# A change to a kernel

A Trainium2 kernel in Tile for eight cores. Each change is traced through the code before it is run; then its result is given, and at the end why.

## The inputs

From the reference program:

~~~python
D_MODEL = 1024
BATCH = 1
SEQ = 2048
DEPTH = 1
M_HEADS = 4
M_DH = D_MODEL // 8
M_W = M_HEADS * M_DH
M_CHUNK = 64
CONV_K = 4
F_HEADS = 8
F_DH = D_MODEL // 16
F_W = F_HEADS * F_DH
Q_BLOCK = 128
D_MIX = M_W + F_W
EPS = 1e-6
SPLITS = (M_W, M_W, M_W, M_W, M_W, M_HEADS, M_HEADS,
          F_W, F_W, F_W, F_W, F_HEADS)
SPLIT_IDX = [int(s) for s in np.cumsum(SPLITS)[:-1]]
D_IN = int(sum(SPLITS))
kernel_name = "hymba_mlstm_fox_adaln_layer"
_drawn_inputs = setup_float32
def setup_float32(seed: int = 0) -> dict:
    key = jax.random.key(0)
    ks = jax.random.split(key, 16)
    f32 = jnp.float32
    x = jax.random.normal(ks[0], (BATCH, SEQ, D_MODEL), f32)
    c = jax.random.normal(ks[1], (BATCH, D_MODEL), f32)
    norm_g = 1.0 + 0.02 * jax.random.normal(ks[2], (DEPTH, D_MODEL), f32)
    w_ada = 0.5 * D_MODEL ** -0.5 * jax.random.normal(ks[3], (DEPTH, D_MODEL, 3 * D_MODEL), f32)
    b_ada = 0.02 * jax.random.normal(ks[4], (DEPTH, 3 * D_MODEL), f32)
    w_in = D_MODEL ** -0.5 * jax.random.normal(ks[5], (DEPTH, D_MODEL, D_IN), f32)
    conv_w = CONV_K ** -0.5 * jax.random.normal(ks[6], (DEPTH, CONV_K, 2 * M_W), f32)
    conv_b = 0.01 * jax.random.normal(ks[7], (DEPTH, 2 * M_W), f32)
    b_igate = 0.1 * jax.random.normal(ks[8], (DEPTH, M_HEADS), f32)
    b_fgate_m = (jnp.linspace(3.0, 6.0, M_HEADS, dtype=f32)[None, :]
                 + 0.1 * jax.random.normal(ks[9], (DEPTH, M_HEADS), f32))
    mlstm_norm_g = 1.0 + 0.02 * jax.random.normal(ks[10], (DEPTH, M_W), f32)
    b_fgate_f = (jnp.linspace(1.0, 5.0, F_HEADS, dtype=f32)[None, :]
                 + 0.1 * jax.random.normal(ks[11], (DEPTH, F_HEADS), f32))
    fox_qnorm_g = 1.0 + 0.02 * jax.random.normal(ks[12], (DEPTH, F_DH), f32)
    fox_knorm_g = 1.0 + 0.02 * jax.random.normal(ks[13], (DEPTH, F_DH), f32)
    w_out = D_MIX ** -0.5 * jax.random.normal(ks[14], (DEPTH, D_MIX, D_MODEL), f32)
    return {"x": x, "c": c, "norm_g": norm_g, "w_ada": w_ada, "b_ada": b_ada,
            "w_in": w_in, "conv_w": conv_w, "conv_b": conv_b, "b_igate": b_igate,
            "b_fgate_m": b_fgate_m, "mlstm_norm_g": mlstm_norm_g, "b_fgate_f": b_fgate_f,
            "fox_qnorm_g": fox_qnorm_g, "fox_knorm_g": fox_knorm_g, "w_out": w_out}
def setup_float32(seed=0):
    import zlib
    import numpy as np
    out = dict(_drawn_inputs(seed))
    spreads = {}
    factors = {'norm_g': 6.396,
     'b_ada': 2.937,
     'conv_b': 64.0,
     'b_igate': 64.0,
     'mlstm_norm_g': 29.023,
     'fox_qnorm_g': 8.0,
     'fox_knorm_g': 8.0}
    for name, (base, spread) in spreads.items():
        noise = np.random.default_rng([zlib.crc32(name.encode()), seed]).standard_normal(out[name].shape)
        drawn = base * np.exp(spread * noise) if base else spread * noise
        out[name] = __import__('jax').numpy.asarray(drawn.astype(out[name].dtype))
    for name, factor in factors.items():
        out[name] = (out[name] * factor).astype(out[name].dtype)
    return out
def setup_inputs():
    return {k: jnp.asarray(v).astype(jnp.bfloat16) for k, v in setup_float32(0).items()}
~~~

## The kernel

This version passes the check below. Parts that the changes do not touch are left out, as marked.

~~~python
import math
import concourse.bass as bass
from concourse import mybir
ACT = mybir.ActivationFunctionType
ALU = mybir.AluOpType
AX = mybir.AxisListType
BF = mybir.dt.bfloat16
F32 = mybir.dt.float32
P = 128
PAD = 4
GROUPS = [list(range(8))]
NEG = -1.0e30
EPS = 1e-6
LNS = math.log(1.0 / math.sqrt(128.0))
# ... lines 15 to 17 left out
def kernel(tc, ins, outs):
# ... lines 19 to 21 left out
    par = pid % 2
    hd = pid // 2
    V, S, G, T = nc.vector, nc.scalar, nc.gpsimd, nc.tensor
    from contextlib import ExitStack
    with ExitStack() as es:
        sb = es.enter_context(tc.sbuf_pool(name="sb", bufs=1))
        big = es.enter_context(tc.sbuf_pool(name="big", bufs=1))
        w1 = es.enter_context(tc.sbuf_pool(name="w1", bufs=1))
        xhp = es.enter_context(tc.sbuf_pool(name="xhp", bufs=2))
        q2p = es.enter_context(tc.sbuf_pool(name="q2p", bufs=16))
        wk = es.enter_context(tc.sbuf_pool(name="wk", bufs=2))
        ps = es.enter_context(tc.psum_pool(name="ps", bufs=2))
        ps1 = es.enter_context(tc.psum_pool(name="ps1", bufs=1))
        def mm_tile(name="mm"):
            return ps.tile([P, 512], F32, tag="mm", name=name)
        def s_tile(dt=F32, name="S"):
            return ps.tile([P, 2048 if dt == BF else 1024], dt, tag="S", name=name)
        def tp_tile(dt, name="tp"):
            return ps1.tile([P, 1024 if dt == BF else 512], dt, tag="tp", name=name)
        dinfo = mybir.DependencyInfo(mybir.DependencyClass.Sync, mybir.DependencyReason.DATA)
        rows = sb.tile([32, P], BF, name="rows")
        crows = sb.tile([16, P], BF, name="crows")
        wa = w1.tile([P, 8, 384], BF, tag="wa", name="wa")
# ... lines 45 to 51 stand in the diff
        gq = sb.tile([P, 64], BF, name="gq")
        gk = sb.tile([P, 64], BF, name="gk")
        gm_ = sb.tile([P, P], BF, name="gm_")
        gbb = sb.tile([P, 3], BF, name="gbb")
        gb = sb.tile([P, 3], F32, name="gb")
        xs = sb.tile([P, 4, 512], BF, name="xs")
        win = ins["w_in"][0].rearrange("(k p) c -> p k c", p=P)
        for h in range(2):
            nc.sync.dma_start(out=xo[:, h, :], in_=ins["x"][0, bass.ds(pid * 128 + 1024 * h, 128), :])
# ... lines 61 to 64 left out
        for s in range(4):
            nc.sync.dma_start(out=wf[:, :, 64 * s:64 * s + 64], in_=win[:, :, bass.ds(pid * 64 + 2568 + 512 * s, 64)])
        nc.sync.dma_start(out=wf[:, :, 256:257], in_=win[:, :, bass.ds(pid + 4616, 1)])
        nc.sync.dma_start(out=wf[:, :, 257:265], in_=win[:, :, 2560:2568])
        nc.sync.dma_start(out=gq[:], in_=ins["fox_qnorm_g"][0:1, :].broadcast_to([P, 64]))
        nc.sync.dma_start(out=gk[:], in_=ins["fox_knorm_g"][0:1, :].broadcast_to([P, 64]))
        for q in range(2):
            nc.sync.dma_start(out=crows[4 * q:4 * q + 4, :], in_=ins["conv_w"][0, :, bass.ds(hd * 128 + 512 * q, 128)])
            nc.sync.dma_start(out=crows[8 + q:9 + q, :], in_=ins["conv_b"][0:1, bass.ds(hd * 128 + 512 * q, 128)])
        nc.sync.dma_start(out=gbb[:, 0:1], in_=ins["b_fgate_f"][0:1, bass.ds(pid, 1)].broadcast_to([P, 1]))
        nc.sync.dma_start(out=gbb[:, 1:2], in_=ins["b_igate"][0:1, bass.ds(hd, 1)].broadcast_to([P, 1]))
        nc.sync.dma_start(out=gbb[:, 2:3], in_=ins["b_fgate_m"][0:1, bass.ds(hd, 1)].broadcast_to([P, 1]))
# ... lines 77 to 81 left out
        def mid_loads(dep):
            ld = after(dep)
            for s in range(2):
                ld(wqk[:, :, 128 * s:128 * s + 128], win[:, :, bass.ds(hd * 128 + 512 * s, 128)])
        def late_loads(dep):
            ld = after(dep)
            for s, o in enumerate((1024, 1536, 2048)):
                ld(wm[:, :, 128 * s:128 * s + 128], win[:, :, bass.ds(hd * 128 + o, 128)])
# ... lines 90 to 95 left out
        idf = sb.tile([P, P], F32, name="idf")
# ... lines 97 to 105 left out
        flag = sb.tile([P, 1], F32, name="flag")
        V.memset(ones[:], 1.0)
        V.memset(idf[:], 0.0)
        G.affine_select(out=idf[:], in_=idf[:], compare_op=ALU.not_equal, fill=1.0, base=0,
                        pattern=[[-1, P]], channel_multiplier=1)
# ... lines 111 to 130 left out
        def late(d, dep):
            tc.add_manual_dep(d.ins, dep.ins.name, dinfo, reason="not before it is needed")
# ... lines 133 to 141 left out
        def prep_c(h):
            tp = s_tile(BF, "tpx")
# ... lines 144 to 167 left out
        def bias_rows(c0, w, n, dst, na=2):
# ... lines 169 to 172 left out
        with tc.manual_schedule(engines={mybir.EngineType.PE, mybir.EngineType.Activation, mybir.EngineType.DVE}):
            V.tensor_copy(idb[:], idf[:])
            tp = tp_tile(BF)
# ... lines 176 to 190 left out
            tp = tp_tile(BF)
# ... lines 192 to 210 left out
            bfc = S.copy(Bf[:], bp[:, 0:265])
        more_constants()
        gqk = sb.tile([P, 64], F32, name="gqk")
        qa = sb.tile([P, 16, P], BF, name="qa")
        ka = w1.tile([P, 16, P], BF, tag="B", name="ka")
        late(G.memset(qa[:], 0.0), pows[1])
        late(G.memset(ka[:], 0.0), pows[1])
        G.memset(qa[:, :, 64:67], 1.0)
        G.memset(ka[:, :, 67:68], 1.0)
# ... lines 220 to 222 left out
        late(V.scalar_tensor_tensor(gqk[:], gq[:], 0.125, gk[:], ALU.mult, ALU.mult), bfc)
        def group_a(gi):
            u = us[gi]
            g4 = slice(gi * 4, gi * 4 + 4)
            if gi < 3:
                G.tensor_copy(ug[:, g4, 0:9], u[:, :, 256:265])
            sq = w1.tile([P, 4, P], F32, tag="Dm", name="sq")
            S.activation(sq[:], u[:, :, 0:128], ACT.Square)
            kg = wk.tile([P, 4, 64], F32, tag="kg", name="kg")
            G.tensor_tensor(kg[:], u[:, :, 64:128], gqk[:].unsqueeze(1).broadcast_to([P, 4, 64]), ALU.mult)
            rs = wk.tile([P, 8], F32, tag="rs", name="rs")
            V.tensor_reduce(rs[:], sq[:].rearrange("p r (a d) -> p (r a) d", a=2), AX.X, ALU.add)
            V.tensor_scalar(rs[:], rs[:], 1.0 / 64, EPS, ALU.mult, ALU.add)
            G.tensor_tensor(rs[:], rs[:], mhalf[:, 0:8], ALU.pow)
            G.tensor_copy(va[:, g4, 0:64], u[:, :, 128:192])
            tz = wk.tile([P, 4, 64], F32, tag="tz", name="tz")
            S.activation(tz[:], u[:, :, 192:256], ACT.Tanh, scale=0.5)
            V.scalar_tensor_tensor(sz[:, g4, :], tz[:], 1.0, u[:, :, 192:256], ALU.add, ALU.mult)
            return kg, rs
        def group_b(gi, kr):
            u = us[gi]
            g4 = slice(gi * 4, gi * 4 + 4)
            kg, rs = kr
            rsv = rs[:].rearrange("p (r a) -> p r a", a=2)
            V.tensor_tensor(qa[:, g4, 0:64], u[:, :, 0:64], rsv[:, :, 0:1].broadcast_to([P, 4, 64]), ALU.mult)
# ... lines 248 to 261 stand in the diff
        V.memset(ex[:], 0.0)
        cum = sb.tile([P, 2, 16], F32, name="cum")
        nf = sb.tile([P, 16], F32, name="nf")
        nf2 = sb.tile([P, 16], F32, name="nf2")
        def fox_pair(rt):
            pa = s_tile()
            for a in range(2):
                for k in range(8):
                    T.matmul(pa[:, a * 512:a * 512 + 265], hraw[:, (rt + a) // 8, (rt + a) % 8, k * P:(k + 1) * P],
                             wfs[:, k, 0:265], start=(k == 0), stop=(k == 7))
            if rt // 4 not in us:
                us[rt // 4] = wk.tile([P, 4, 266], F32, tag="u", name="u")
            V.tensor_tensor(us[rt // 4][:, rt % 4:rt % 4 + 2, 0:265],
                            pa[:].rearrange("p (a b) -> p a b", a=2)[:, :, 0:265],
                            Bf[:].unsqueeze(1).broadcast_to([P, 2, 265]), ALU.add)
        qkT = [None, None]
        wh = sb.tile([P, 10], F32, name="wh")
        dg = sb.tile([P, 8, P], BF, name="dg")
        bq = sb.tile([P, 2], F32, name="bq")
        bqf = sb.tile([P, 2], F32, name="bqf")
        Bm = sb.tile([P, 384], F32, name="Bm")
        bhl = sb.tile([2, 256], BF, name="bhl")
        bl2 = sb.tile([2, 2, 256], BF, name="bl2")
        ones2 = sb.tile([2, P], BF, name="ones2")
        def qk_fold():
            bp = ps1.tile([P, 512], F32, tag="O", name="bq_ps")
            for q in range(2):
                for k in range(8):
                    T.matmul(bp[:, 2 * q:2 * q + 2], wqk[:, k, q * P:(q + 1) * P], shb[:, k, :],
                             start=(k == 0), stop=(k == 7))
            V.tensor_reduce(bq[:], bp[:, 0:4].rearrange("p (a b) -> p a b", a=2), AX.X, ALU.add)
            V.tensor_scalar(bqf[:], bq[:], flag[:], None, ALU.mult)
        to = sb.tile([P, 8, P], F32, name="to")
        vm = sb.tile([P, 8, 132], BF, name="vm")
        gz = w1.tile([P, 8, P], F32, tag="wa", name="gz")
        gmh = sb.tile([P, P], F32, name="gmh")
        kn_ = sb.tile([P, 8, P], BF, name="kn_")
        V.memset(vm[:, :, 128:129], 1.0)
        V.memset(ones2[:], 1.0)
        uTs = [None, None]
        def own(r, k):
            return hown[:, r, k * P:(k + 1) * P]
        def qk_proj(q):
# ... lines 305 to 325 stand in the diff
            qkT[q] = qk_
            pend_ = []
            for h in range(2):
                pc = mm_tile()
                for t in range(4):
                    b0 = PAD - 3 + t + h * 512
                    T.matmul(pc[:], dg[:, 4 * q + t, :], uT[:, b0:b0 + 512], start=(t == 0), stop=(t == 3))
                    yield 0.26
                th = xhp.tile([P, 512], F32, tag="xh", name="th")
                S.activation(th[:], pc[:], ACT.Tanh, scale=0.5, bias=wh[:, 8 + q:9 + q])
                sv = wk.tile([P, 512], F32, tag="junk", name="sv")
                S.activation(sv[:], pc[:], ACT.Identity, scale=0.5, bias=wh[:, 8 + q:9 + q])
                pend_.append((h, th, sv))
            for h, th, sv in pend_:
                V.scalar_tensor_tensor(qk_[:, h * 512:(h + 1) * 512], th[:], 1.0, sv[:], ALU.add, ALU.mult)
        def v_proj():
            pa = s_tile()
            for r in range(8):
# ... lines 344 to 370 stand in the diff
        mv = sb.tile([P, 8, 2], F32, name="mv")
        hs = w1.tile([P, 8, P], F32, tag="wf", name="hs")
# ... lines 373 to 388 stand in the diff
                G.tensor_tensor(vwe[:, h4, 0:129], vm[:, h4, 0:129], we[:, h4].unsqueeze(2).broadcast_to([P, 4, 129]),
                                ALU.mult)
        ceb = sb.tile([P, 130], BF, name="ceb")
        V.memset(ceb[:, 129:130], 0.0)
        def end_mm():
            ce = ps1.tile([P, 512], F32, tag="O", name="ce")
            for j in range(8):
                T.matmul(ce[:, 0:129], kn_[:, j, :], vwe[:, j, 0:129], start=(j == 0), stop=(j == 7))
            V.tensor_copy(ceb[:, 0:129], ce[:, 0:129])
            cea = sb.tile([P, 8, 130], BF, name="cea")
            with tc.collective(replica_groups=GROUPS, shared_outs=[cea[:]], sems=1, stream="m") as cc:
                n0 = cc.remote_dma_broadcast_einops(cea[:], ceb[:], remote_sem=cc.sems[0], repeat="R p f -> S p R f")
                cc.wait_inc(cc.sems[0], n0, acquire=[cea[:]])
            return cea
        def vws_part():
            G.tensor_tensor(vws[:, :, 0:129], vm[:, 0:7, 0:129], wsj[:, 0:7].unsqueeze(2).broadcast_to([P, 7, 129]),
                            ALU.mult)
        def mlstm_prep(h4):
            mb = mm_tile()
# ... lines 408 to 431 stand in the diff
            for jj in range(4):
                cs = slice((j4 * 4 + jj) * P, (j4 * 4 + jj + 1) * P)
                T.matmul(sp[:, jj * P:(jj + 1) * P], kmT[:, cs], qT[:, cs], start=True, stop=True)
                yield 0.07
            s4 = slice(j4 * 4, j4 * 4 + 4)
            V.tensor_tensor(sts[:, s4, :], Wt[:, s4, :], sp[:].rearrange("p (a b) -> p a b", a=4), ALU.mult)
        def mlstm_c0(cea):
            V.tensor_scalar(C[:], cea[:, bass.ds(hd * 2, 1), 0:129].rearrange("p a b -> p (a b)"), flag[:], None, ALU.mult)
# ... lines 440 to 456 stand in the diff
            V.bn_stats(bs[:], hs[:, j, :])
            V.bn_aggr(mv[:, j, :], bs[:])
            V.scalar_tensor_tensor(hs[:, j, :], hs[:, j, :], mv[:, j, 0:1], gz[:, j, :], ALU.subtract, ALU.mult)
        def m4(z):
            c4 = slice(z * 4, z * 4 + 4)
            V.scalar_tensor_tensor(dn[:, c4], nms[:, c4, 128], -1.0, em[:, c4], ALU.mult, ALU.max)
            V.tensor_tensor(dn[:, c4], dn[:, c4], nms[:, c4, 128], ALU.max)
            rc = sb.tile([P, 4], F32, name=f"rc{z}")
            V.reciprocal(rc[:], dn[:, c4])
            V.tensor_scalar(rc[:], rc[:], 0.5, None, ALU.mult)
            vv = sb.tile([P, 4], F32, name=f"vv{z}")
            V.tensor_tensor(vv[:], mv[:, c4, 1], rc[:], ALU.mult)
            V.tensor_tensor(vv[:], vv[:], rc[:], ALU.mult)
            V.tensor_scalar(vv[:], vv[:], EPS, None, ALU.add)
            G.tensor_tensor(vv[:], vv[:], mhalf[:, 0:4], ALU.pow)
            return rc, vv
        def m5(z, rv):
            rc, vv = rv
            V.tensor_tensor(vv[:], vv[:], rc[:], ALU.mult)
            for jj in range(4):
                jz = z * 4 + jj
                G.tensor_tensor(ym[z][:, 2 * jj:2 * jj + 2, :],
                                hs[:, jz, :].unsqueeze(1).broadcast_to([P, 2, P]),
                                vv[:, jj:jj + 1].unsqueeze(2).broadcast_to([P, 2, P]), ALU.mult)
# ... lines 481 to 488 left out
        def do_max(i):
            n = (i + 1) * P
            npair = 1 if n <= 1024 else 2
            res = qa[:, i, 67:68]
            if i == 0:
                sp_ = s_tile()
                T.matmul(sp_[:, 0:P], q1[:, 0:P], kT[:, 0:P], start=True, stop=False)
                T.matmul(sp_[:, 0:P], idb[:], maskS[:], start=False, stop=True)
                V.tensor_reduce(res, sp_[:, 0:P], AX.X, ALU.max, negate=True)
                yield 0.3
                return
            w = n // (2 * npair)
            mx = wk.tile([P, 2], F32, tag="mx", name="mx")
            for pr in range(npair):
                sp_ = s_tile()
                for h in range(2):
                    c0 = (2 * pr + h) * w
                    last = c0 + w == n
                    T.matmul(sp_[:, h * 512:h * 512 + w], q1[:, i * P:(i + 1) * P], kT[:, c0:c0 + w],
                             start=True, stop=not last)
                    if last:
                        T.matmul(sp_[:, h * 512 + w - P:h * 512 + w], idb[:], maskS[:], start=False, stop=True)
                V.tensor_reduce(res if npair == 1 else mx[:, pr:pr + 1],
                                sp_[:].rearrange("p (a b) -> p a b", a=2)[:, :, 0:w], AX.XY, ALU.max,
                                negate=(npair == 1))
                yield w / 480.0
            if npair == 2:
                V.tensor_reduce(res, mx[:], AX.X, ALU.max, negate=True)
        def do_q2(i):
            tq = tp_tile(BF)
            T.transpose(tq[:, 0:P], qa[:, i, :], idb[:])
            q2 = q2p.tile([P, P], BF, tag="q2", name="q2")
            S.copy(q2[:], tq[:, 0:P])
            q2s[i] = q2
# ... lines 523 to 526 left out
        def do_att(i):
# ... lines 528 to 532 left out
            for g in range(ngr):
                lo, hi = edges[g], edges[g + 1]
                st_ = s_tile()
                for jj in range(hi - lo):
                    j = lo + jj
                    T.matmul(st_[:, jj * P:(jj + 1) * P], kT[:, j * P:(j + 1) * P], q2[:],
                             start=True, stop=(j != i))
                    if j == i:
                        T.matmul(st_[:, jj * P:(jj + 1) * P], idb[:], maskT[:], start=False, stop=True)
                pt = wk.tile([P, 1024], BF, tag="pt", name="pt")
                S.activation(pt[:, 0:(hi - lo) * P], st_[:, 0:(hi - lo) * P], ACT.Exp)
                flush()
                def pv(lo=lo, hi=hi, pt=pt):
                    if lo == 0:
                        o_box.append(ps1.tile([P, 512], F32, tag="O", name="O"))
# ... lines 548 to 551 left out
                    if hi == nb:
                        rd = wk.tile([P, 1], F32, tag="rd", name="rd")
                        V.reciprocal(rd[:], o_[:, 64:65])
                        t = i % 4
                        V.scalar_tensor_tensor(yf[i // 4][:, 2 * t:2 * t + 2, :],
                                               o_[:, 0:64].unsqueeze(1).broadcast_to([P, 2, 64]), rd[:],
                                               sz[:, i, :].unsqueeze(1).broadcast_to([P, 2, 64]), ALU.mult, ALU.mult)
                pend.append(pv)
                yield 0.3 + 0.1 * (hi - lo)
# ... lines 561 to 563 left out
                                                    rearrange="R p S f -> S p R f")
                cc.wait_inc(cc.sems[0], n0, acquire=[yfr[q][:]])
        yT2 = w1.tile([P, 2, 8, P], BF, tag="xT", name="yT2")
        yTs = [yT2[:, 0], yT2[:, 1]]
        def finish_a(q):
            tp_ = tp_tile(BF)
# ... lines 570 to 576 stand in the diff
            for h in range(4):
                T.transpose(tp_[:, h * P:(h + 1) * P], yfr[q][:, 2 * h:2 * h + 2, :].rearrange("p a b -> p (a b)"),
                            idb[:])
# ... lines 580 to 586 stand in the diff
            V.tensor_tensor(ob[:], xs[:, q, :], po[:], ALU.add)
            if q == 0:
                obrs.append(big.tile([P, 4, 8, 512], BF, tag="big", name="obr"))
            obr = obrs[0][:, q]
            with tc.collective(replica_groups=GROUPS, shared_outs=[obr], sems=1, stream="o") as cc:
                n0 = cc.remote_dma_broadcast_einops(obr, ob[:], remote_sem=cc.sems[0], repeat="R p f -> S p R f")
# ... lines 593 to 596 left out
        queue = []
        def fill(t):
            while t > 0 and queue:
                try:
                    t -= next(queue[0])
                except StopIteration:
                    queue.pop(0)
        def drain():
            fill(1e9)
        with tc.manual_schedule(engines=engs):
            krs = {}
            for rt in range(0, 16, 2):
                fox_pair(rt)
                if rt % 4 == 2 and rt < 14:
                    krs[rt // 4] = group_a(rt // 4)
                if rt in (4, 8, 12):
                    group_b(rt // 4 - 1, krs[rt // 4 - 1])
                if rt == 4:
                    tp = tp_tile(BF)
                    T.transpose(tp[:, 0:10], crows[0:10, :], idb[0:10, 0:10])
                    S.copy(wh[:, 0:8], tp[:, 0:8])
# ... lines 618 to 623 stand in the diff
                        S.activation(wqk[:, k, :], wqk[:, k, :], ACT.Copy, scale=av[:, k:k + 1])
            bpm = ps1.tile([P, 512], F32, tag="O", name="bpm")
            bias_rows(0, wm, 384, bpm, 1)
            V.tensor_copy(ug[:, 12:16, 0:9], us[3][:, :, 256:265])
            for c, o in enumerate((slice(0, 1), bass.ds(hd + 1, 1), bass.ds(hd + 5, 1))):
                V.tensor_scalar(gt[:, c, :], ug[:, :, o].rearrange("p r o -> p (r o)"), gb[:, c:c + 1], None, ALU.add)
            gf = gt[:, 0:3:2, :]
            ab = sb.tile([P, 2, 16], F32, name="ab")
            V.scalar_tensor_tensor(ab[:], gf, -1.0, gf, ALU.mult, ALU.max)
            krs[3] = group_a(3)
            S.activation(ab[:], ab[:], ACT.Exp, scale=-1.0)
            S.activation(ab[:], ab[:], ACT.Ln, bias=1.0)
            S.copy(Bm[:], bpm[:, 0:384])
            for k in range(0, 8, 2):
                V.tensor_scalar(wm[:, k + 1, :], wm[:, k + 1, :], av[:, k + 1:k + 2], None, ALU.mult)
                if k == 2:
                    lf = sb.tile([P, 2, 16], F32, name="lf")
                    V.scalar_tensor_tensor(lf[:], gf, 0.0, ab[:], ALU.min, ALU.subtract)
                S.activation(wm[:, k, :], wm[:, k, :], ACT.Copy, scale=av[:, k:k + 1])
            queue.append(qk_proj(1))
            fill(2.2)
# ... lines 645 to 649 left out
            for a in range(2):
                V.tensor_tensor_scan(ex[:, a, 1:17], ones[:, 0:16], tot[:, 32 + 16 * a:48 + 16 * a], 0.0, ALU.mult, ALU.add)
            V.tensor_add(cum[:], tot[:, 0:32].rearrange("p (a b) -> p a b", a=2), ex[:, :, 0:16])
            B_, I_ = cum[:, 1, :], gt[:, 1, :]
            gmn = sb.tile([P, 16], F32, name="gmn")
            V.tensor_tensor(gmn[:], I_, B_, ALU.subtract)
            V.tensor_scalar(nf[:], cum[:, 0, :], -1.0, None, ALU.mult)
            G.tensor_copy(bhl[:], Bm[0:2, 128:384])
            G.tensor_tensor(bl2[:, 0, :], Bm[0:2, 128:384], bhl[:], ALU.subtract)
            G.tensor_scalar(bl2[:, 1, :], bl2[:, 0, :], idf[0:2, 1:2], None, ALU.mult)
            G.tensor_scalar(bhl[:], bhl[:], idf[0:2, 0:1], None, ALU.mult)
            G.tensor_tensor(bl2[:, 0, :], bhl[:], bl2[:, 1, :], ALU.add)
            G.tensor_copy(bl2[:, 1, :], bl2[:, 0, :])
            group_b(3, krs[3])
            V.tensor_copy(ka[:, :, 64], nf[:])
            V.tensor_tensor(nf2[:], nf[:], ka[:, :, 64], ALU.subtract)
# ... lines 666 to 672 stand in the diff
            grow = sb.tile([16, P], F32, name="grow")
# ... lines 674 to 680 stand in the diff
            tmx = sb.tile([1, 16], F32, name="tmx")
# ... lines 682 to 688 stand in the diff
            pre = sb.tile([P, 17], F32, name="pre")
            V.tensor_copy(pre[:], tp[:, 0:17])
            V.tensor_scalar(sc0[:], sc0[:], tp[0:16, 32:33], None, ALU.max)
            ownt = sb.tile([P, 3, 8], F32, name="ownt")
            preO = sb.tile([P, 9], F32, name="preO")
# ... lines 694 to 777 stand in the diff
                        m5(0, rv[0])
                    if s_ == 9:
# ... lines 780 to 795 stand in the diff
                    while i not in q2s:
                        yield -1
                    yield from do_att(i)
# ... lines 799 to 826 stand in the diff
~~~

## The check

Each version is built for the chip and then run in the instruction-level simulator with its race detector on. The run must end, and the outputs must be finite and agree with the reference within bounds. A version can fail by a data race, a semaphore race, a deadlock, NaN or inf, wrong values, a read of memory that it has not written, or a refusal by the build. The simulator fills memory that was never written with NaN and refuses most reads of bytes that still belong to an earlier tile. Tile gives a tile its slot at its first write; tiles of one tag take their slots in the order in which the code first writes them, while other ready work may be reordered; a deadlock over slots is found when the kernel is built.

## Change 1, to the kernel above

~~~diff
--- before.py
+++ after.py
@@ -45,7 +45,7 @@
         xo = w1.tile([P, 2, 1024], BF, tag="A", name="xo")
         wf = w1.tile([P, 8, 266], BF, tag="wf", name="wf")
         wm = sb.tile([P, 8, 384], BF, name="wm")
-        wqk = sb.tile([P, 8, 256], BF, name="wqk")
+        wqk = w1.tile([P, 8, 256], BF, tag="wqk", name="wqk")
         wo = sb.tile([P, 8, 512], BF, name="wo")
         hraw = big.tile([P, 2, 8, 1024], BF, tag="big", name="hraw")
         hown = sb.tile([P, 8, 1024], BF, name="hown")
@@ -248,14 +248,14 @@
             V.tensor_tensor(ka[:, g4, 0:64], kg[:], rsv[:, :, 1:2].broadcast_to([P, 4, 64]), ALU.mult)
         kT = sb.tile([P, 2048], BF, name="kT")
         q1 = sb.tile([P, 2048], BF, name="q1")
-        def aug_transpose(dst, src, g2):
+        def aug_transpose(dst, src, g2, dve=False):
             tp_ = ps.tile([P, 1024], BF, tag="mm", name="tpa")
             for r in range(8):
                 T.transpose(tp_[:, r * P:(r + 1) * P], src[:, g2 * 8 + r, :], idb[:])
-            if g2:
-                V.tensor_copy(dst[:, 1024:2048], tp_[:])
+            if dve:
+                V.tensor_copy(dst[:, g2 * 1024:(g2 + 1) * 1024], tp_[:])
             else:
-                S.copy(dst[:, 0:1024], tp_[:])
+                S.copy(dst[:, g2 * 1024:(g2 + 1) * 1024], tp_[:])
         V.memset(va[:, :, 64:65], 2.0)
         gt = sb.tile([P, 3, 16], F32, name="gt")
         ex = sb.tile([P, 2, 17], F32, name="ex")
@@ -305,21 +305,26 @@
             if uTs[0] is None:
                 uTs[0] = w1.tile([P, 2, PAD + 1024], BF, tag="A", name="uT")
             uT = uTs[0][:, q, :]
-            pp = mm_tile()
+            pp = ps1.tile([P, 512], F32, tag="O", name="pp")
             for k in range(8):
                 T.matmul(pp[:, 0:PAD], wqk[:, k, q * P:(q + 1) * P], hraw[:, 0, 7, k * P + P - PAD:(k + 1) * P],
                          start=(k == 0), stop=(k == 7))
             yield 0.15
-            pa = s_tile()
+            S.activation(uT[:, 0:PAD], pp[:, 0:PAD], ACT.Identity, scale=flag[:], bias=bqf[:, q:q + 1])
+            big_ = s_tile() if q == 1 else None
+            parts = []
             for h4 in range(2):
+                pa = big_[:, h4 * 512:h4 * 512 + 512] if q == 1 else mm_tile()[:]
                 for k in range(8):
-                    T.matmul(pa[:, h4 * 512:h4 * 512 + 512], wqk[:, k, q * P:(q + 1) * P],
+                    T.matmul(pa, wqk[:, k, q * P:(q + 1) * P],
                              hown[:, h4 * 4:h4 * 4 + 4, k * P:(k + 1) * P], start=(k == 0), stop=(k == 7))
                     yield 0.26
-                if h4 == 0:
-                    S.activation(uT[:, 0:PAD], pp[:, 0:PAD], ACT.Identity, scale=flag[:], bias=bqf[:, q:q + 1])
-                S.activation(uT[:, PAD + h4 * 512:PAD + (h4 + 1) * 512], pa[:, h4 * 512:h4 * 512 + 512], ACT.Identity,
-                             bias=bq[:, q:q + 1])
+                parts.append((h4, pa))
+                if q == 1 and h4 == 0:
+                    continue
+                while parts:
+                    h_, pa_ = parts.pop(0)
+                    S.activation(uT[:, PAD + h_ * 512:PAD + (h_ + 1) * 512], pa_, ACT.Identity, bias=bq[:, q:q + 1])
         def qk_conv(q):
             uT = uTs[0][:, q, :]
             qk_ = sb.tile([P, 1024], BF, name=f"qk{q}")
@@ -344,27 +349,25 @@
                 for k in range(8):
                     T.matmul(pa[:, r * P:(r + 1) * P], own(r, k), wm[:, k, 0:P], start=(k == 0), stop=(k == 7))
                     yield 0.066
-                if r % 4 == 3:
-                    V.tensor_tensor(vm[:, r - 3:r + 1, 0:P], pa[:, (r - 3) * P:(r + 1) * P].rearrange("p (a b) -> p a b", a=4),
-                                    Bm[:, 0:P].unsqueeze(1).broadcast_to([P, 4, P]), ALU.add)
-        def oz_proj(r4):
-            pa = s_tile()
-            for b in range(2):
-                T.matmul(pa[:, b * 512:b * 512 + 512], ones2[:], bl2[:].rearrange("p a b -> p (a b)"), start=True, stop=False)
-                for a in range(2):
-                    c0 = b * 512 + a * 256
-                    for k in range(8):
-                        T.matmul(pa[:, c0:c0 + 256], own(r4 * 4 + b * 2 + a, k), wm[:, k, P:384],
-                                 start=False, stop=(a == 1 and k == 7))
-                        yield 0.13
-            pv_ = pa[:].rearrange("p (a b) -> p a b", a=4)
-            rs_ = slice(r4 * 4, r4 * 4 + 4)
-            tz = w1.tile([P, 4, P], F32, tag="Dm", name="tzm")
+            for h in range(2):
+                V.tensor_tensor(vm[:, 4 * h:4 * h + 4, 0:P], pa[:, h * 512:h * 512 + 512].rearrange("p (a b) -> p a b", a=4),
+                                Bm[:, 0:P].unsqueeze(1).broadcast_to([P, 4, P]), ALU.add)
+        def oz_proj(r2):
+            pa = mm_tile()
+            T.matmul(pa[:], ones2[:], bl2[:].rearrange("p a b -> p (a b)"), start=True, stop=False)
+            for a in range(2):
+                for k in range(8):
+                    T.matmul(pa[:, a * 256:a * 256 + 256], own(r2 * 2 + a, k), wm[:, k, P:384],
+                             start=False, stop=(a == 1 and k == 7))
+                    yield 0.13
+            pv_ = pa[:].rearrange("p (a b) -> p a b", a=2)
+            rs_ = slice(r2 * 2, r2 * 2 + 2)
+            tz = wk.tile([P, 2, P], F32, tag="tzm", name="tzm")
             S.activation(tz[:], pv_[:, :, P:256], ACT.Tanh, scale=0.5)
             S.activation(to[:, rs_, :], pv_[:, :, 0:P], ACT.Tanh, scale=0.5)
+            S.activation(to[:, rs_, :], to[:, rs_, :], ACT.Identity, bias=1.0)
             V.scalar_tensor_tensor(gz[:, rs_, :], tz[:], 1.0, pv_[:, :, P:256], ALU.add, ALU.mult)
-            S.activation(to[:, rs_, :], to[:, rs_, :], ACT.Identity, bias=1.0)
-            G.tensor_tensor(gz[:, rs_, :], gz[:, rs_, :], gmh[:].unsqueeze(1).broadcast_to([P, 4, P]), ALU.mult)
+            G.tensor_tensor(gz[:, rs_, :], gz[:, rs_, :], gmh[:].unsqueeze(1).broadcast_to([P, 2, P]), ALU.mult)
         ymr = [sb.tile([P, 8, P], BF, name=f"ymr{z}") for z in range(2)]
         ym = [sb.tile([P, 8, P], BF, name=f"ym{z}") for z in range(2)]
         dn = sb.tile([P, 8], F32, name="dn")
@@ -373,16 +376,20 @@
         Wt = w1.tile([P, 8, P], F32, tag="wfs", name="Wt")
         nms = w1.tile([P, 8, 132], F32, tag="B", name="nms")
         C = sb.tile([P, 129], F32, name="C")
-        vwe = sb.tile([P, 8, 132], BF, name="vwe")
-        vws = sb.tile([P, 7, 132], BF, name="vws")
+        vw2 = wk.tile([P, 16, 132], BF, tag="u", name="vw2")
+        vwe, vws = vw2[:, 0:8], vw2[:, 8:15]
         sts = w1.tile([P, 8, P], BF, tag="A", name="sts")
-        cbs = sb.tile([P, 8, 132], BF, name="cbs")
+        cbs = wk.tile([P, 8, 132], BF, tag="u", name="cbs")
         cus = w1.tile([P, 7, 129], F32, tag="xT", name="cus")
+        wq2 = w1.tile([P, 2, 1024], BF, tag="wqk", name="wq2")
+        wrow = wq2[:, 0, :].rearrange("p (a b) -> p a b", a=8)
+        qp = wq2[:, 1, :]
+        preL = sb.tile([P, 9], F32, name="preL")
         def kn_part():
             tp = tp_tile(BF)
             for j in range(8):
                 T.transpose(tp[:, j * P:(j + 1) * P], qkT[1][:, j * P:(j + 1) * P], idb[:])
-            V.tensor_copy(kn_[:], tp[:].rearrange("p (a b) -> p a b", a=8))
+            S.copy(kn_[:], tp[:].rearrange("p (a b) -> p a b", a=8))
         def vw_part():
             for h in range(2):
                 h4 = slice(4 * h, 4 * h + 4)
@@ -408,24 +415,25 @@
             for jj in range(4):
                 T.matmul(mb[:, jj * P:(jj + 1) * P], sel[:, h4 * 4 + jj, :], Mrow[:], start=True, stop=True)
                 yield 0.26
+            for jj in range(4):
+                j = h4 * 4 + jj
+                S.activation(wrow[:, j, :], mb[:, jj * P:(jj + 1) * P], ACT.Exp, scale=-1.0, bias=preL[:, j:j + 1])
             Dm = w1.tile([P, 4, P], F32, tag="Dm", name="Dm")
             V.tensor_tensor(Dm[:], maskL[:].unsqueeze(1).broadcast_to([P, 4, P]),
                             mb[:].rearrange("p (a b) -> p a b", a=4), ALU.subtract)
             for jj in range(4):
                 j = h4 * 4 + jj
                 S.activation(Wt[:, j, :], Dm[:, jj, :], ACT.Exp, bias=gO[:, j:j + 1])
+            G.tensor_tensor(qp[:, h4 * 512:h4 * 512 + 512], qkT[0][:, h4 * 512:h4 * 512 + 512],
+                            wrow[:, h4 * 4:h4 * 4 + 4, :].rearrange("p a b -> p (a b)"), ALU.mult)
         def mlstm_cu():
-            cu = s_tile()
-            for j in range(6):
-                c0 = (j // 3) * 512 + (j % 3) * 129
-                T.matmul(cu[:, c0:c0 + 129], kn_[:, j, :], vws[:, j, 0:129], start=True, stop=True)
-                yield 0.07
-            S.copy(cus[:, 0:6, :].rearrange("p (a b) c -> p a (b c)", a=2),
-                   cu[:].rearrange("p (a b) -> p a b", a=2)[:, :, 0:387])
-            cu = mm_tile()
-            T.matmul(cu[:, 0:129], kn_[:, 6, :], vws[:, 6, 0:129], start=True, stop=True)
-            yield 0.07
-            S.copy(cus[:, 6, :], cu[:, 0:129])
+            for j0 in (0, 3, 6):
+                n_ = min(3, 7 - j0)
+                cu = mm_tile()
+                for jj in range(n_):
+                    T.matmul(cu[:, jj * 129:jj * 129 + 129], kn_[:, j0 + jj, :], vws[:, j0 + jj, 0:129], start=True, stop=True)
+                yield 0.07 * n_
+                S.copy(cus[:, j0:j0 + n_, :].rearrange("p a b -> p (a b)"), cu[:, 0:n_ * 129])
         def mlstm_st(j4):
             qT, kmT = qkT
             sp = mm_tile()
@@ -440,17 +448,14 @@
             V.tensor_copy(cbs[:, 0, 0:129], C[:])
         def mlstm_c(j):
             V.scalar_tensor_tensor(C[:], C[:], dec[:, j:j + 1], cus[:, j, :], ALU.mult, ALU.add)
-            V.tensor_copy(cbs[:, j + 1, 0:129], C[:])
+            S.copy(cbs[:, j + 1, 0:129], C[:])
         def m1(j):
             cs = slice(j * P, (j + 1) * P)
             nm = mm_tile()
-            T.matmul(nm[:, 132:261], qkT[0][:, cs], cbs[:, j, 0:129], start=True, stop=True)
-            T.matmul(nm[:, 0:129], sts[:, j, :], vm[:, j, 0:129], start=True, stop=True)
+            T.matmul(nm[:, 0:129], sts[:, j, :], vm[:, j, 0:129], start=True, stop=False)
+            T.matmul(nm[:, 0:129], qp[:, cs], cbs[:, j, 0:129], start=False, stop=True)
             S.copy(nms[:, j, 0:129], nm[:, 0:129])
-            return nm
-        def m2(j, nm):
-            V.scalar_tensor_tensor(nms[:, j, 0:129], nm[:, 132:261], wint[:, j:j + 1], nms[:, j, 0:129],
-                                   ALU.mult, ALU.add)
+        def m2(j):
             G.tensor_tensor(hs[:, j, :], to[:, j, :], nms[:, j, 0:128], ALU.mult)
         def m3(j):
             bs = wk.tile([P, 6], F32, tag="bs", name="bs")
@@ -570,7 +575,7 @@
             yT = yTs[q % 2]
             for h in range(4):
                 T.transpose(tp_[:, h * P:(h + 1) * P], ymr[q % 2][:, 2 * h + q // 2, :], idb[:])
-            V.tensor_copy(yT[:, 0:4, :], tp_[:, 0:512].rearrange("p (a b) -> p a b", a=4))
+            S.copy(yT[:, 0:4, :], tp_[:, 0:512].rearrange("p (a b) -> p a b", a=4))
         def finish(q):
             tp_ = tp_tile(BF)
             yT = yTs[q % 2]
@@ -580,7 +585,7 @@
             po = mm_tile()
             for k in range(4):
                 T.matmul(po[:], yT[:, k, :], wo[:, k, :], start=(k == 0), stop=False)
-            V.tensor_copy(yT[:, 4:8, :], tp_[:, 0:512].rearrange("p (a b) -> p a b", a=4))
+            S.copy(yT[:, 4:8, :], tp_[:, 0:512].rearrange("p (a b) -> p a b", a=4))
             for k in range(4, 8):
                 T.matmul(po[:], yT[:, k, :], wo[:, k, :], start=False, stop=(k == 7))
             ob = sb.tile([P, 512], BF, name=f"ob{q}")
@@ -618,6 +623,8 @@
                     S.mul(wh[:, 8:10], tp[:, 8:10], 0.5)
                     for c in range(8):
                         S.activation(dg[:, c, :], idb[:], ACT.Copy, scale=wh[:, c:c + 1])
+                if rt == 8:
+                    aug_transpose(q1, qa, 0)
                 if rt == 10:
                     qk_fold()
                     for k in range(8):
@@ -666,7 +673,7 @@
             V.tensor_copy(ka[:, :, 65], nf2[:])
             V.tensor_tensor(ka[:, :, 66], nf2[:], ka[:, :, 65], ALU.subtract)
             queue.append(v_proj())
-            fill(1.3)
+            fill(0.8)
             tp = tp_tile(F32)
             T.transpose(tp[0:16, 0:P], gmn[:], idf[:])
             sc0 = sb.tile([16, P], F32, name="sc0")
@@ -674,7 +681,8 @@
             V.tensor_copy(grow[:], tp[0:16, 0:P])
             V.tensor_tensor_scan(sc0[:], grow[:], grow[:], 0.0, ALU.max, ALU.max)
             S.activation(tab[:, 0:1], tab[:, 0:1], ACT.Tanh)
-            fill(1.2)
+            fill(0.8)
+            aug_transpose(kT, ka, 0)
             tp = tp_tile(F32)
             T.transpose(tp[0:1, 0:16], sc0[:, P - 1:P], idf[0:16, 0:16])
             prow = sb.tile([1, 17], F32, name="prow")
@@ -682,7 +690,8 @@
             V.memset(prow[:], 0.0)
             V.tensor_copy(tmx[:], tp[0:1, 0:16])
             V.tensor_tensor_scan(prow[:, 1:17], tmx[:], tmx[:], 0.0, ALU.max, ALU.max)
-            fill(0.8)
+            aug_transpose(kT, ka, 1)
+            fill(0.6)
             tp = tp_tile(F32)
             T.matmul(tp[:, 0:17], ones[0:1, :], prow[:], start=True, stop=True)
             T.transpose(tp[0:16, 32:33], prow[:, 0:16], idf[0:1, 0:1])
@@ -694,84 +703,89 @@
             gO, MO, BO = ownt[:, 0, :], ownt[:, 1, :], ownt[:, 2, :]
             V.tensor_copy(gO, gmn[:, bass.ds(par * 8, 8)])
             V.tensor_copy(preO[:], pre[:, bass.ds(par * 8, 9)])
+            V.tensor_copy(BO, cum[:, 1, bass.ds(par * 8, 8)])
             we = sb.tile([P, 8], F32, name="we")
             V.tensor_scalar(we[:], gO, preO[:, 8:9], None, ALU.subtract)
             S.activation(we[:], we[:], ACT.Exp)
-            V.tensor_copy(BO, cum[:, 1, bass.ds(par * 8, 8)])
-            fill(1.0)
+            fill(0.8)
             tp = tp_tile(F32)
             T.transpose(tp[:, 0:16], sc0[:], idf[0:16, 0:16])
             Mn = sb.tile([P, 16], F32, name="Mn")
             V.tensor_copy(Mn[:], tp[:, 0:16])
-            V.tensor_copy(MO, Mn[:, bass.ds(par * 8, 8)])
             wsj = sb.tile([P, 8], F32, name="wsj")
             V.tensor_tensor(wsj[:], gO, preO[:, 1:9], ALU.subtract)
+            V.tensor_copy(MO, Mn[:, bass.ds(par * 8, 8)])
             S.activation(wsj[:], wsj[:], ACT.Exp)
             dec = sb.tile([P, 8], F32, name="dec")
             V.tensor_tensor(dec[:], preO[:, 0:8], preO[:, 1:9], ALU.subtract)
+            V.tensor_scalar(preL[:], preO[:], LNS, None, ALU.add)
             S.activation(dec[:], dec[:], ACT.Exp)
+            aug_transpose(q1, qa, 1)
             drain()
-            aug_transpose(kT, ka, 0)
-            queue.append(qk_conv(1))
-            fill(1.0)
+            vw_part()
             tp = tp_tile(F32)
             T.transpose(tp[0:8, 0:P], MO, idf[:])
             Mrow = sb.tile([8, P], F32, name="Mrow")
             V.tensor_copy(Mrow[:], tp[0:8, 0:P])
-            vw_part()
-            drain()
-            aug_transpose(kT, ka, 1)
             em = sb.tile([P, 8], F32, name="em")
             V.tensor_tensor(em[:], BO, MO, ALU.add)
+            V.tensor_scalar(gmh[:], gm_[:], 0.5, None, ALU.mult)
             V.tensor_scalar(em[:], em[:], -1.0, 80.0, ALU.mult, ALU.min)
-            wint = sb.tile([P, 8], F32, name="wint")
-            V.tensor_tensor(wint[:], preO[:, 0:8], MO, ALU.subtract)
-            V.tensor_scalar(wint[:], wint[:], LNS, None, ALU.add)
-            V.tensor_scalar(gmh[:], gm_[:], 0.5, None, ALU.mult)
-            aug_transpose(q1, qa, 0)
-            queue.append(oz_proj(0))
-            fill(1.2)
-            kn_part()
-            fill(1.0)
-            cea = end_mm()
             S.activation(em[:], em[:], ACT.Exp)
-            S.activation(wint[:], wint[:], ACT.Exp)
-            drain()
-            aug_transpose(q1, qa, 1)
-            vws_part()
             gbc = sb.tile([P, 512], F32, name="gbc")
             gsel = sb.tile([P, 4], F32, name="gsel")
             V.tensor_copy(gsel[:], mod[:, bass.ds(par * 4 + 16, 4)])
-            queue.extend([qk_proj(0), do_max(0), do_max(1), do_max(2), mlstm_prep(0), do_max(3), mlstm_cu()])
-            fill(4.4)
-            gp = mm_tile()
-            for c in range(4):
-                T.matmul(gp[:, c * P:(c + 1) * P], gsel[:, c:c + 1].broadcast_to([P, P]), idf[:], start=True, stop=True)
-            V.tensor_copy(gbc[:], gp[:])
-            for k in range(4):
-                G.tensor_tensor(wo[:, k, :], wo[:, k, :], gbc[:], ALU.mult)
-            drain()
-            queue.extend([qk_conv(0), do_max(4), mlstm_prep(1), do_max(5), oz_proj(1)])
-            drain()
-            for i in range(3):
-                do_q2(i)
-            queue.extend([mlstm_st(0), do_max(6), mlstm_st(1), do_max(7)])
-            drain()
-            mlstm_c0(cea)
-            for i in range(3, 6):
-                do_q2(i)
+            done = set()
+            def wait(*keys):
+                while not done.issuperset(keys):
+                    yield -1
+            def p_stream():
+                yield from qk_conv(1)
+                done.add("conv1")
+                yield from oz_proj(0)
+                yield from qk_proj(0)
+                yield from oz_proj(1)
+                yield from qk_conv(0)
+                yield from mlstm_prep(0)
+                yield from mlstm_cu()
+                yield from mlstm_st(0)
+                done.add("st0")
+                yield from oz_proj(2)
+                yield from mlstm_prep(1)
+                yield from mlstm_st(1)
+                done.add("st1")
+                yield from oz_proj(3)
+                done.add("oz")
+                gp = mm_tile()
+                for c in range(4):
+                    T.matmul(gp[:, c * P:(c + 1) * P], gsel[:, c:c + 1].broadcast_to([P, P]), idf[:], start=True, stop=True)
+                    yield 0.26
+                S.copy(gbc[:], gp[:])
+                done.add("gbc")
+            def e_stream():
+                yield from wait("conv1")
+                yield 1.6
+                kn_part()
+                yield 1.4
+                cea = end_mm()
+                vws_part()
+                yield 6.0
+                mlstm_c0(cea)
+                done.add("c0")
             def m_stream():
-                nmt = {}
+                yield from wait("c0", "st0")
                 rv = {}
                 for s_ in range(11):
+                    if s_ == 4:
+                        yield from wait("st1", "oz")
+                    if 0 <= s_ - 2 < 8:
+                        m3(s_ - 2)
                     if s_ < 7:
                         mlstm_c(s_)
-                    if 0 <= s_ - 2 < 8:
-                        m3(s_ - 2)
                     if 0 <= s_ - 1 < 8:
-                        m2(s_ - 1, nmt.pop(s_ - 1))
+                        m2(s_ - 1)
                     if s_ < 8:
-                        nmt[s_] = m1(s_)
+                        m1(s_)
                     if s_ == 5:
                         rv[0] = m4(0)
                     if s_ == 6:
@@ -780,16 +794,21 @@
                         rv[1] = m4(1)
                     if s_ == 10:
                         m5(1, rv[1])
-                    if s_ in (1, 2, 7, 8):
-                        k = {1: 4, 2: 5, 7: 6, 8: 7}[s_]
-                        G.tensor_tensor(wo[:, k, :], wo[:, k, :], gbc[:], ALU.mult)
-                    yield 1.1
+                        done.add("m")
+                    yield 1.0
+            def w_stream():
+                yield from wait("gbc")
+                for k in range(8):
+                    G.tensor_tensor(wo[:, k, :], wo[:, k, :], gbc[:], ALU.mult)
+                    yield 2.5
+                done.add("wo")
             def x_stream():
-                for i in range(8, 16):
-                    yield from do_max(i)
-                    do_q2(i - 2)
-                    yield 0.2
-                do_q2(14)
+                for i in range(16):
+                    for c in do_max(i):
+                        yield 2.1 * c
+                    if i > 0:
+                        do_q2(i - 1)
+                yield 0.5
                 do_q2(15)
             def a_stream():
                 for i in range(16):
@@ -799,28 +818,24 @@
                     if i % 4 == 3:
                         flush()
                         exchange(i // 4)
-                    if i in (8, 10, 13):
-                        q = {8: 0, 10: 1, 13: 2}[i]
-                        while not mdone[0]:
-                            yield -1
+                    if i in (9, 11, 13):
+                        q = (i - 9) // 2
+                        yield from wait("m", "wo")
                         finish_a(q)
                         finish(q)
                     if i == 14:
                         finish_a(3)
                 finish(3)
-            mdone = [False]
-            streams = {"m": [m_stream(), 0.0], "x": [x_stream(), 0.0], "a": [a_stream(), 0.0]}
+            streams = [["p", p_stream(), 0.0, 2.0], ["e", e_stream(), 0.0, 1.0], ["x", x_stream(), 0.0, 1.0],
+                       ["m", m_stream(), 0.0, 1.0], ["w", w_stream(), 0.0, 1.0], ["a", a_stream(), 8.0, 1.3]]
             while streams:
-                nm_s = min(streams, key=lambda z_: streams[z_][1])
+                st_m = min(streams, key=lambda z_: z_[2])
                 try:
-                    dt_ = next(streams[nm_s][0])
+                    dt_ = next(st_m[1])
                 except StopIteration:
-                    del streams[nm_s]
-                    if nm_s == "m":
-                        mdone[0] = True
+                    streams.remove(st_m)
                     continue
                 if dt_ < 0:
-                    others = [v_[1] for k_, v_ in streams.items() if k_ != nm_s]
-                    streams[nm_s][1] = min(others) + 0.01
+                    st_m[2] = min([z_[2] for z_ in streams if z_ is not st_m]) + 0.05
                 else:
-                    streams[nm_s][1] += dt_
+                    st_m[2] += dt_ * st_m[3]
~~~

### Trace

1. The hunks, in order.
 - `wqk` moves from `sb` to `w1` tag "wqk".
 - `aug_transpose` evacuates with `S.copy` unless `dve` is set.
 - `qk_proj`: `pp` moves to PSUM tag "O". For q=1 the result stays in one S tile; for q=0 it goes into two mm tiles.
 - `v_proj` evacuates at its end. `oz_proj` handles two rows in one mm bank, with `tzm` in `wk`.
 - `vwe`/`vws` become views of `vw2`, `wk` tag "u"; `cbs` also takes "u". `wq2` (`wrow`, `qp`) takes "wqk". `preL` is new.
 - `mlstm_prep` adds `wrow` and `qp`; `mlstm_cu` uses mm tiles; `m1` accumulates both products; `m2` loses `wint`.
 - `finish` copies go to ACT. The transposes of `qa` and `ka` move earlier.
 - The tail becomes six streams, p, e, x, m, w and a, with a `done` set.

2. Slot "wqk". `wqk` has 8*256*2 = 4096 B and `wq2` has 2*1024*2 = 4096 B. `wq2` is first written by `S.activation(wrow[:, j, :]...` in `mlstm_prep(0)`. The last read of `wqk` is in `qk_proj(0)`. `p_stream` runs `qk_proj(0)`, `oz_proj(1)`, `qk_conv(0)`, `mlstm_prep(0)` in sequence, so the release precedes the new write.

3. Slot "u", two buffers of 4*266*4 = 4256 B. `vw2` has 16*132*2 = 4224 B and `cbs` 2112 B. First-write order is us[0..3], then `vw2` in `vw_part`, then `cbs` in `mlstm_c0`. The last printed read of `us[3]` is in `group_b(3, krs[3])`, well before `vw_part`. Both fit. SBUF falls by 2112+1848+2112 B and gains 2048 B for `tzm` and 36 B for `preL`, so space shrinks.

4. PSUM: mm 2 banks, S 2*2 banks, tp 1, O 1, which is 8. `cu` needs 387*4 = 1548 B and the `oz_proj` tile 2048 B; each fits a bank.

5. Early transposes. At rt=8 `group_b(1, ...)` is issued just above `aug_transpose(q1, qa, 0)`, so `qa[:, 0:8, 0:64]` is written. Columns 64:67 hold 1.0 and column 67 is still 0, as `do_max` writes it later. `aug_transpose(kT, ka, 0)` follows `group_b(3)` and the writes of `ka` columns 64, 65 and 66. `q1` half 1 comes before the streams. All four halves exist before the first `do_max`.

6. Producers across streams. `kn_part` waits for "conv1", added after `qk_conv(1)` has issued its last DVE writes, at p time 8*0.52 = 4.16. `kn_part` is near 5.8; `end_mm` and `vws_part` near 7.2. `mlstm_cu` reads `kn_` and `vws` only after `qk_proj(0)`, which ends near 16.9. For s_=0..3, `m_stream` needs `sts[0:4]`, `qp` half 0, `cus` and `to` rows 0..2: all come before "st0". `gz` rows 0 and 1 come from `oz_proj(0)`. From s_=4 it waits for "st1" and "oz". At s_=9, `m3(7)` runs before `m4(1)`, and "m" is added after `m5(1)`. `finish` waits for "m" and "wo".

7. Does tag "O", one buffer, deadlock? `ce` is written and read within one step. `pp` is held over `yield 0.15`. A tile of `do_att` is written inside `pv`; with two groups it would be held over a yield too. In manual order a PE write that waits for a slot released by a later instruction is dangerous, so times are needed. p: conv ends at 4.16, sixteen yields of 0.26 lead to 8.32, `pp` matmuls are issued there, and its reader `S.activation(uT[:, 0:PAD], ...` at 8.62.

8. a starts at 8.0; `do_att(0)` yields 0.4*1.3 = 0.52, so its next trip is at 8.52, inside the window. There `do_att(1)` issues its scores and `Exp`, then `flush()` issues `pv` of block 0, whose O write waits for `pp` to be released. Can ACT reach the `uT` activation? x goes 0.63, 1.19, 2.03, 3.15, 4.55, 6.23, 8.19, 10.43, so no `do_q2` copy falls between. e sleeps until about 13.2; m and w only poll. ACT in this stretch therefore has the `Exp` of block 1, whose scores are ahead of `pv` on PE, and then the `uT` activation, whose `pp` is ahead too. DVE's `V.reciprocal` waits for `pv`, but nothing ACT needs before the activation stands behind it. The chain is acyclic: it closes on this timetable.

9. Two-group attention. `pt` holds 1024 columns, eight blocks; the edges are in left-out lines. By i=8, a has passed 8 + 6.0*1.3 = 15.8, after both `ce` and the last `pp`. No other O user remains afterwards.

10. Tag mm. p holds at most one mm tile over yields; `m1` writes and copies its tile in one step. During `oz_proj(2)`, several `m1` tiles pass beside the held one. Does that need a third buffer? Slots are taken from a free pool, so each `m1` reuses the other slot. `finish` runs only after "m" and "wo", when p's mm use is over.

11. Tag S: `v_proj` and `qk_proj(1)` hold tiles in turn, with `aug_transpose` on mm. In the streams `do_max` and `do_att` use S within one step. `hraw` (tag "big") is last read by `pp` of q=0, before `obr`; `sts` (tag "A") follows `qk_conv(0)`; `yT2` (tag "xT") follows the last `cus` read through "m".

12. Arithmetic. The old code scaled the inter-chunk product by exp(pre_j - M_t + LNS). Now `mb` broadcasts M_t over partitions, `wrow` = exp(-M_t + preO_j + LNS), and `qp` scales column t of the transposed q. The product is the same. M_t is a running maximum including the prefix, so the exponential is at most 1/sqrt(128). New rounding is two bf16 steps on one term. In `m1`, `start=True` then `start=False` over the same 129 columns accumulates, as the Trainium skill's PSUM page states for the written bits.

13. `oz_proj`: the bias matmul covers all 512 columns with start, and the rest accumulate. Three `cu` products with start in one bank are complete products in disjoint columns; clearing bits leaves data intact. The new GpSimd operands, `qp`, `wrow` and `qkT[0]`, are in SBUF; the GpSimd rule against PSUM is respected.

14. Polling: a waiting stream gets the least time of the others plus 0.05, so it climbs past a working stream. When a waits for "m" and "wo", m or w is still in the list, so `min` is never empty.

15. Forecast: no fault is established. The riskiest access is the O write of `pv` at 8.52 while `pp` is live, closed by the `S.activation(uT[:, 0:PAD], ...` being the next ACT instruction without a dependence behind it. Remaining doubt lies in left-out lines and in the rounding of `wrow`. A pass is the likelier result.

Verdict before the run: it passes the check (chance of passing: 77 in 100).

### Result

The version passed the check.

## Why change 1 passed

A near version deadlocked:

~~~text
concourse.bass_interp.DeadlockException: Deadlock detected!
Tile O_1049 (needed by I-1050, InstMatmult from kernel.py::556) is waiting for a slot of tag 'O' (without tag= or offset=, a tile's tag is its name) of pool 'ps1' (bufs=1); all of that tag's slots are held by pp_1034.
If the tiles on a line above must be live at the same time, raise bufs= for their tag or give some of them another tag.
Core 0, ins I-1052, InstReciprocal from kernel.py::560 deadlocked waiting for instruction I-1050, InstMatmult from kernel.py::556 to complete in instruction I-1052
[cut]
~~~

From that version to this one:

~~~diff
--- before.py
+++ after.py
@@ -311,4 +311,5 @@
                          start=(k == 0), stop=(k == 7))
             yield 0.15
+            S.activation(uT[:, 0:PAD], pp[:, 0:PAD], ACT.Identity, scale=flag[:], bias=bqf[:, q:q + 1])
             big_ = s_tile() if q == 1 else None
             parts = []
@@ -322,6 +323,4 @@
                 if q == 1 and h4 == 0:
                     continue
-                if h4 == 1 and q == 1 or h4 == 0:
-                    S.activation(uT[:, 0:PAD], pp[:, 0:PAD], ACT.Identity, scale=flag[:], bias=bqf[:, q:q + 1])
                 while parts:
                     h_, pa_ = parts.pop(0)
~~~

The place that could most easily have broken is tag "O", one slot in `ps1`, now shared by `pp` and attention's O tile across interleaved streams.

In `qk_proj(0)`, p issues the `pp` matmuls at 8*0.52 + 16*0.26 = 8.32 and yields 0.15*2.0. At 8.52 a's second step issues block 1's scores, their `Exp`, then block 0's `pv`, whose O write waits for `pp`. At 8.62 p issues `S.activation(uT[:, 0:PAD], pp[:, 0:PAD], ...`. Nothing else enters the ACT queue between, and that `Exp` has its scores ahead of `pv` on PE, so `pp` is freed.

The near version issued that activation, for q=0, only after eight more yields, near 12.78. By then a's 9.17 step had queued block 2's `Exp` ahead of it on ACT, likely the closing link: its scores stand behind the blocked `pv` on PE. The message names the rest: O_1049 waits, "all of that tag's slots are held by pp_1034", and I-1052 waits on I-1050.

The deciding rule, from the code's manual order and the message: with one slot, the holder's release must not be queued behind work that needs the waiting write, or that needs an instruction queued behind that write.

On a chip. No chip run of this version is shown, and a pass in the simulator leaves that open.

The trace in hindsight. The forecast was right. Steps 7 and 8 decided it: they singled out the O write at 8.52 while `pp` is live and closed it by the activation at 8.62. The recount gives the same times: conv to 4.16, `oz_proj(0)` to 8.32, x steps at 8.19 and 10.43, a at 8.52; a's next step, which the trace did not list, is at 9.17.



Step 9 rested on left-out `edges` lines for when two groups begin; step 10 on slots coming from a free pool. The pass settles, for the simulator, the doubt over the left-out lines and over rounding in `wrow` and `qp`.

To carry over. When a change puts a one-slot PSUM tag under streams that interleave on hand-ordered queues, list what other streams issue between the tile's first write and its last read, and check that the read is not queued behind work that depends on the next user of the slot.
